# A change to a kernel

A Trainium2 kernel in Tile. Each change is traced through the code before it is run; then its result is given, and at the end why.

## The inputs

From the reference program:

~~~python
D_MODEL = 1024
BATCH = 1
SEQ = 256
DEPTH = 2
N_MIXERS = 2
N_POOL_GROUPS = 4
POOL_GROUP = D_MODEL // N_POOL_GROUPS
POOL_WINDOWS = (2, 4, 8, 16)
N_HEADS = 16
QK_NOPE = 64
QK_ROPE = 32
V_HEAD = 64
Q_LORA = D_MODEL // 4
KV_LORA = D_MODEL // 8
ROPE_THETA = 10000.0
D_FF = 11 * D_MODEL // 4
Q_BLOCK = 128
EPS = 1e-6
N_MOD = 9
N_POOL_LAYERS = (DEPTH + 1) // 2
N_MLA_LAYERS = DEPTH // 2
ATTN_SCALE = (QK_NOPE + QK_ROPE) ** -0.5
kernel_name = "hybrid_pool_mla_macaron_encoder"
_drawn_inputs = setup_inputs
def setup_inputs(seed: int = 0) -> dict:
    key = jax.random.key(seed)
    ks = jax.random.split(key, 20)
    n = jax.random.normal
    f32 = jnp.float32
    return {
        "x": n(ks[0], (BATCH, SEQ, D_MODEL), f32),
        "c": n(ks[1], (BATCH, D_MODEL), f32),
        "ada_w": n(ks[2], (DEPTH, D_MODEL, N_MOD * D_MODEL), f32) * (0.5 * D_MODEL ** -0.5),
        "ada_b": n(ks[3], (DEPTH, N_MOD * D_MODEL), f32) * 0.01,
        "norm_g": 1.0 + 0.05 * n(ks[4], (DEPTH, 6, D_MODEL), f32),
        "ffn_w_in": n(ks[5], (DEPTH, 2, D_MODEL, 2 * D_FF), f32) * D_MODEL ** -0.5,
        "ffn_w_out": n(ks[6], (DEPTH, 2, D_FF, D_MODEL), f32) * D_FF ** -0.5,
        "pool_w": n(ks[7], (N_POOL_LAYERS, N_POOL_GROUPS, POOL_GROUP, POOL_GROUP), f32) * POOL_GROUP ** -0.5,
        "pool_b": n(ks[8], (N_POOL_LAYERS, N_POOL_GROUPS, POOL_GROUP), f32) * 0.01,
        "pool_scale": 1.0 + 0.05 * n(ks[9], (N_POOL_LAYERS, D_MODEL), f32),
        "mla_w_in": n(ks[10], (N_MLA_LAYERS, D_MODEL, Q_LORA + KV_LORA + QK_ROPE), f32) * D_MODEL ** -0.5,
        "mla_q_norm": 1.0 + 0.05 * n(ks[11], (N_MLA_LAYERS, Q_LORA), f32),
        "mla_kv_norm": 1.0 + 0.05 * n(ks[12], (N_MLA_LAYERS, KV_LORA), f32),
        "mla_w_uq": n(ks[13], (N_MLA_LAYERS, Q_LORA, N_HEADS, QK_NOPE + QK_ROPE), f32) * Q_LORA ** -0.5,
        "mla_w_uk": n(ks[14], (N_MLA_LAYERS, KV_LORA, N_HEADS, QK_NOPE), f32) * KV_LORA ** -0.5,
        "mla_w_uv": n(ks[15], (N_MLA_LAYERS, KV_LORA, N_HEADS, V_HEAD), f32) * KV_LORA ** -0.5,
        "mla_w_o": n(ks[16], (N_MLA_LAYERS, N_HEADS * V_HEAD, D_MODEL), f32) * (N_HEADS * V_HEAD) ** -0.5,
    }
def setup_inputs(seed=0):
    import zlib
    import numpy as np
    out = dict(_drawn_inputs(seed))
    spreads = {}
    factors = {'pool_b': 4.215, 'mla_q_norm': 5.6}
    for name, (base, spread) in spreads.items():
        noise = np.random.default_rng([zlib.crc32(name.encode()), seed]).standard_normal(out[name].shape)
        drawn = base * np.exp(spread * noise) if base else spread * noise
        out[name] = __import__('jax').numpy.asarray(drawn.astype(out[name].dtype))
    for name, factor in factors.items():
        out[name] = (out[name] * factor).astype(out[name].dtype)
    return out
~~~

## The kernel

This version passes the check below. Parts that the changes do not touch are left out, as marked.

~~~python
import math
from contextlib import ExitStack
import numpy as np
import concourse.bass as bass
import concourse.tile as tile
from concourse import mybir
from concourse.masks import make_identity
from concourse._compat import with_exitstack
F32 = mybir.dt.float32
F32R = mybir.dt.float32r
AF = mybir.ActivationFunctionType
ALU = mybir.AluOpType
AX = mybir.AxisListType
P = 128
D = 1024
S = 256
NT = S // P
KD = D // P
DFF = 2816
CW = 256
# ... lines 21 to 23 left out
HEADS = 16
NG = 4
GW = D // NG
# ... lines 27 to 32 left out
def kernel_body(
# ... lines 34 to 53 left out
    qtab: bass.AP,
    ktab: bass.AP,
    out: bass.AP,
):
    nc = tc.nc
    PSUM = bass.MemoryType.PSUM
    cpool = ctx.enter_context(tc.tile_pool(name="const", bufs=1))
    hlp = ctx.enter_context(tc.tile_pool(name="hl", bufs=N_HL))
    rawp = ctx.enter_context(tc.tile_pool(name="raw", bufs=N_RAW))
    rowp = ctx.enter_context(tc.tile_pool(name="row", bufs=2))
    smallp = ctx.enter_context(tc.tile_pool(name="small", bufs=2))
    statp = ctx.enter_context(tc.tile_pool(name="stat", bufs=4))
    psum = ctx.enter_context(tc.tile_pool(name="psum", bufs=2, space=PSUM))
# ... lines 67 to 69 left out
        return rawp.tile([P, 2048], F32, tag="raw", name=name)
    def tr_tile(name):
        return psum.tile([P, 512], F32, tag="tr", name=name)
    def acc_tile(t, name):
        return [psum.tile([P, 512], F32, tag=f"acc{t}{hf}", name=f"{name}_{hf}", bufs=1) for hf in range(2)]
    def hT_tile(t, part, name):
        return rowp.tile([P, KD, P], F32R, tag=f"hT{part}{t}", name=name, bufs=1)
# ... lines 77 to 83 left out
    def warm(n, tag, bufs):
        scratch = psum.tile([P, 512], F32, tag=tag, name="warm", bufs=bufs)
        def more(n):
            for _ in range(n):
                nc.tensor.matmul(scratch[:, 0:P], lhsT=ident, rhs=ident, start=True, stop=True)
        more(n)
        return more
    c_col = cpool.tile([P, KD], F32, name="c_col")
    nc.sync.dma_start(c_col, c_in.rearrange("o (p k) -> p (o k)", k=KD))
    xt = [rowp.tile([P, D], F32, tag=f"x{t}", name=f"x{t}", bufs=1) for t in range(NT)]
    def load_x(t):
        nc.sync.dma_start(xt[t], x_in[0, t * P : (t + 1) * P, :])
    ident = cpool.tile([P, P], F32, name="ident")
    make_identity(nc, ident)
    ones = cpool.tile([P, P], F32, name="ones")
    nc.vector.memset(ones, 1.0)
    mhalf = cpool.tile([P, 1], F32, name="mhalf")
    nc.vector.memset(mhalf, -0.5)
    sc = cpool.tile([P, KD], F32, name="sc")
    nc.scalar.activation(sc, c_col, AF.Silu)
    cols = cpool.tile([P, 96 + 144 + 3], F32, name="cols")
# ... lines 105 to 107 left out
    def load_columns(parts, base):
        rows = rowp.tile([P, 512], F32, tag="bc", name="rows", bufs=4)[:, :P]
# ... lines 110 to 130 left out
    class Bulk:
        def __init__(self):
# ... lines 133 to 137 left out
            self.after = []
        def add(self, key, load, high, low):
            self.tasks.append((key, load, high, low))
# ... lines 141 to 161 left out
        def high(self, key):
            i = self.index(key)
            self.advance()
            assert i < self.loaded
            self.high_to(i)
        def high_part(self, key, a, b):
            assert self.tasks[self.highs][0] == key or a > 0
            self.advance()
            assert self.index(key) < self.loaded
            self.tasks[self.index(key)][2](a, b)
            if a == 0:
                self.highs += 1
        def low_part(self, key, a, b, last):
            i = self.index(key)
            self.tasks[i][3](a, b)
            if last:
                assert i == self.done
                self.done += 1
                self.advance()
        def until(self, key):
            i = self.index(key)
            while self.done <= i:
                self.step()
# ... lines 185 to 188 left out
        def finish_pe(self, n=99):
            self.after += [f() for f in self.fin[:n]]
            self.fin = self.fin[n:]
        def finish(self, n=99):
            self.finish_pe(n)
            for f in self.after:
                f()
            self.after = []
    bulk = Bulk()
    def split_work(name, st, put, width=2048):
        def high(lo_=0, hi_=width):
            if lo_ == 0:
                st.append(hl_tile(f"{name}H"))
            nc.scalar.copy(st[1][:, lo_:hi_], st[0][:, lo_:hi_])
# ... lines 203 to 210 left out
        return high, low
    mods = {}
    held = {}
    def ada_vector(layer, m, finish, hold=None, prefetch=None):
        st = {}
        wv = ada_w[layer].rearrange("(p k) n -> p k n", k=KD)
        def load(q):
            def go():
# ... lines 219 to 221 left out
                nc.sync.dma_start(
                    raw.rearrange("p (k n) -> p k n", k=2), wv[:, 2 * q : 2 * q + 2, m * D : (m + 1) * D]
# ... lines 224 to 226 left out
        def compute(q):
            def go(j0=0, j1=2):
                rv = st[q].rearrange("p (k n) -> p k n", k=2)
                if q == 0 and j0 == 0:
                    st["acc"] = rowp.tile([P, D], F32, tag="acc", name=f"aacc{layer}{m}", bufs=3)
# ... lines 232 to 234 left out
                if q == 3 and j1 == 2:
                    if hold is None:
                        bulk.fin += finish.parts(acc) if hasattr(finish, "parts") else [lambda: finish(acc)]
                    else:
                        held[hold] = lambda *banks: finish(acc, *banks)
            return go
        return [(("ada", layer, m, q), load(q), None, compute(q)) for q in range(4)]
    def ada_half(layer, m, hf, accs, pieces=(1, 1)):
        st = {}
        wv = ada_w[layer].rearrange("(p k) n -> p k n", k=KD)
        c0 = m * D + hf * 512
# ... lines 246 to 254 left out
        def compute(q):
            def go():
                rv = st.pop(q).rearrange("p (k n) -> p k n", k=4)
                if m not in accs:
                    accs[m] = rowp.tile([P, D], F32, tag="acc", name=f"aacc{layer}{m}", bufs=3)
# ... lines 260 to 271 left out
    def finish_cols(layer, m, js=range(KD)):
        def go(acc):
# ... lines 274 to 283 left out
            if (layer, m) not in mods:
                mods[layer, m] = cpool.tile([P, KD], F32, name=f"mod{layer}{m}")
            col = mods[layer, m][:, j0 : j0 + n]
            b = C_B + layer * 72 + m * KD + j0
            def after():
# ... lines 289 to 292 left out
            return after
        return go
    def shift_scale(layer, sub, hold=False):
        pieces = []
        for m in (3 * sub, 3 * sub + 1):
            pieces += ada_vector(layer, m, finish_cols(layer, m), (layer, m) if hold else None)
        return pieces
    def reduce_held(layer, m):
        return held.pop((layer, m))()
    def gate(layer, sub, hold=None):
        m = 3 * sub + 2
        rows = []
        def prefetch():
            for hf in range(2):
                for ap in (
                    ada_b[layer : layer + 1, m * D + hf * 512 : m * D + (hf + 1) * 512],
                    norm_g[layer, 2 * sub + 1 : 2 * sub + 2, hf * 512 : (hf + 1) * 512],
                ):
                    r = rowp.tile([P, 512], F32, tag="bc", name="bc", bufs=4)
                    nc.sync.dma_start(r, ap.to_broadcast([P, 512]))
                    rows.append(r)
        def half(acc, dst, hf, ps):
            nc.tensor.matmul(ps, lhsT=ones, rhs=acc[:, hf * 512 : (hf + 1) * 512], start=True, stop=True)
            def after():
# ... lines 317 to 321 left out
            return after
        def row_tile():
            mods[layer, m] = rowp.tile([P, D], F32, tag="G", name=f"G{layer}{sub}", bufs=1)
            return mods[layer, m]
        def finish(acc, banks):
            dst = row_tile()
            afters = [half(acc, dst, hf, banks[hf]) for hf in range(2)]
            def after(halves):
                for hf in halves:
                    afters[hf]()
            return after
# ... lines 333 to 347 left out
    def sumsq_half(ss, src, hf, scale):
        junk = rowp.tile([P, 512], mybir.dt.bfloat16, tag="junk", name="junk", bufs=1)
# ... lines 350 to 357 left out
    def post_norm(t, y, weight, G, early=(0, 1), ss=None):
        tmp = rowp.tile([P, D], F32, tag="xr", name=f"tmp{t}")
# ... lines 360 to 385 left out
    def pre_scale(t, r):
        xr = rowp.tile([P, D], F32, tag="xr", name=f"xr{t}")
        nc.scalar.activation(xr[:, 0:512], xt[t][:, 0:512], AF.Copy, scale=r)
        nc.vector.tensor_scalar(xr[:, 512:1024], xt[t][:, 512:1024], r, None, op0=ALU.mult)
        return xr
    def turn_half(t, hf, xr, ps=None):
        ps = tr_tile(f"ps_h{t}{hf}") if ps is None else ps
        for j in range(4):
            kk = hf * 4 + j
            nc.tensor.transpose(ps[:, j * P : (j + 1) * P], xr[:, kk * P : (kk + 1) * P], ident)
        return ps
    def mod_half(t, hf, ps, hT, layer, sub, on_act):
        A, B = mods[layer, 3 * sub + 1], mods[layer, 3 * sub]
        hh, hl = hT
        pv = ps.rearrange("p (j q) -> p j q", j=4)
        h = rowp.tile([P, 512], F32, tag="hs", name=f"hs{t}{hf}", bufs=4)
# ... lines 402 to 415 left out
        def high():
            if on_act:
                nc.vector.tensor_copy(hh[:, bsl, :], hv)
            else:
                nc.scalar.copy(hh[:, bsl, :], hv)
        def low():
            nc.vector.tensor_sub(hl[:, bsl, :], hv, hh[:, bsl, :].bitcast(F32))
        return high, low, h
    nop = lambda *a: None
    def new_hT(t):
        return hT_tile(t, "H", f"hTH{t}"), hT_tile(t, "L", f"hTL{t}")
    def pre(t, xr, layer, sub, mid=nop):
        hT = new_hT(t)
        h0, l0, _ = mod_half(t, 0, turn_half(t, 0, xr), hT, layer, sub, True)
        h1, l1, _ = mod_half(t, 1, turn_half(t, 1, xr), hT, layer, sub, False)
        mid()
        h0()
        h1()
        l0()
        l1()
        return hT
    class FFN:
# ... lines 438 to 492 left out
        def need_in(self, c, q):
            bulk.until(("wi", self.layer, self.fi, c, q))
        def high_in(self, c, q):
            bulk.high(("wi", self.layer, self.fi, c, q))
        def high_out(self, c):
            bulk.high(("wo", self.layer, self.fi, c))
        def need_out(self, c):
            bulk.until(("wo", self.layer, self.fi, c))
        def mm_in(self, ps, c, t, hT, ks):
            hh, hl = hT
# ... lines 503 to 505 left out
        def act(self, ps, c, t):
            sil = smallp.tile([P, CW], F32, tag="sil", name=f"sil{c}{t}")
            nc.scalar.activation(sil, ps[:, 0:CW], AF.Silu)
            g = smallp.tile([P, CW], F32, tag="g", name=f"g{c}{t}")
            nc.vector.tensor_mul(g, ps[:, CW : 2 * CW], sil)
            self.st[c, t] = g
        def inn(self, c, t, hT, mid=nop):
            ps = psum.tile([P, 512], F32, tag="in", name=f"in{c}{t}")
            self.mm_in(ps, c, t, hT, range(4))
            mid()
            self.mm_in(ps, c, t, hT, range(4, KD))
            return ps
        def tr(self, c, t):
# ... lines 519 to 522 left out
            gh = smallp.tile([P, 2, P], F32R, tag="gH", name=f"gH{c}{t}", bufs=3)
            gl = smallp.tile([P, 2, P], F32R, tag="gL", name=f"gL{c}{t}", bufs=3)
            split(gh, gl, ps[:, 0 : 2 * P].rearrange("p (a q) -> p a q", a=2))
            self.st[c, t] = (gh, gl)
        def outt(self, c, t, mid=nop):
            if t not in self.acc:
                self.acc[t] = acc_tile(t, f"acc{t}")
# ... lines 530 to 540 left out
            for i, (lhs, rhs, a, hf, f, l) in enumerate(parts):
                if i == 6:
                    mid()
# ... lines 544 to 546 left out
        def head(self, hT0, chain1):
            c1 = chain1()
            self.need_in(0, 1)
            ps = self.inn(0, 0, hT0)
# ... lines 551 to 557 left out
            bulk.low_part(wo0, 0, 1024, False)
            next(c1)
            bulk.low_part(wo0, 1024, 2048, True)
            ps = self.inn(1, 0, hT0)
            self.tr(0, 0)
            hT1 = next(c1)
# ... lines 564 to 566 left out
            ps = self.inn(0, 1, hT1, lambda: self.tr(1, 0))
# ... lines 568 to 570 left out
            ps = self.inn(1, 1, hT1)
# ... lines 572 to 575 left out
            return hT1
        def head_first(self, hT, h0, halves):
            pss = {}
            for c in range(3):
                if c > 0:
                    a = acc_tile(c - 1, f"first{c}")
                for t in range(NT):
# ... lines 583 to 588 left out
                    if c == 1:
                        self.mm_in(pss[c, t], c, t, hT[t], range(4))
                    next(halves)
            def rest(c, t):
                if c == 0:
                    hh, hl = hT[t]
# ... lines 595 to 601 left out
                else:
                    self.mm_in(pss[c, t], c, t, hT[t], range(4, KD))
# ... lines 604 to 612 left out
            self.act(pss[1, 0], 1, 0)
            self.need_out(0)
            rest(1, 1)
            self.tr(0, 1)
            self.act(pss[1, 1], 1, 1)
            rest(2, 0)
            self.tr(1, 0)
            self.act(pss[2, 0], 2, 0)
            self.need_out(1)
            self.outt(0, 0)
            self.tr(1, 1)
            rest(2, 1)
            self.act(pss[2, 1], 2, 1)
            self.need_in(3, 0)
            self.outt(1, 0)
            self.tr(2, 0)
            self.need_in(3, 1)
            self.outt(0, 1)
            self.outt(1, 1)
            self.pend_tr, self.pend_out = [(2, 1)], [(2, 0)]
        def unit(self, c, t, hT):
            summed = len(bulk.fin)
            ps = self.inn(c, t, hT)
            if t == 0:
                self.need_in(c + 1, 1)
                bulk.soft(1)
            else:
                self.need_out(c)
                bulk.soft(1)
            self.act(ps, c, t)
            self.tr(*self.pend_tr[0])
            self.pend_out.append(self.pend_tr.pop(0))
            self.pend_tr.append((c, t))
            if len(self.pend_out) > 1:
                self.outt(*self.pend_out.pop(0))
            bulk.finish(min(summed, 1))
        def body(self, c0, hT):
            for c in range(c0, NCH - 2):
                for t in range(NT):
                    self.unit(c, t, hT[t])
        def tail(self, hT, post0, pre0, after, next_weights, nxt=None, between=nop):
            c9, c10 = NCH - 2, NCH - 1
            self.unit(c9, 0, hT[0])
            self.need_out(c9)
            self.unit(c10, 0, hT[0])
            while len(self.pend_out) > 1:
                self.outt(*self.pend_out.pop(0))
            ps = self.inn(c9, 1, hT[1])
            self.need_out(c10)
            self.tr(c10, 0)
            self.act(ps, c9, 1)
            bulk.finish()
            self.outt(c9, 0)
            self.outt(c10, 0)
            next_weights()
            self.tr(c9, 1)
            ps = self.inn(c10, 1, hT[1])
            s2 = post0(self.acc[0])
            between()
            self.act(ps, c10, 1)
            if nxt is not None:
                bulk.high_part(nxt, 0, 1024)
            xr = after(s2)
            self.outt(c9, 1, lambda: self.tr(c10, 1))
            if nxt is not None:
                bulk.high_part(nxt, 1024, 2048)
            res = pre0(xr)
            self.outt(c10, 1)
            return res
    pool_st = {}
    def pool_task():
        st = []
        def load():
            raw = raw_tile("pw")
            nc.sync.dma_start(
                raw.rearrange("p (k n) -> p k n", n=GW), pool_w[0].rearrange("g (a p) n -> p (g a) n", p=P)
            )
            st.append(raw)
        def put(h, lo):
            pool_st["w"] = (h.rearrange("p (k n) -> p k n", k=KD), lo.rearrange("p (k n) -> p k n", k=KD))
        bulk.add(("pw",), load, *split_work("pw", st, put))
    def pool_consts():
        mx = hl_tile("mix", F32)
        nc.sync.dma_start(mx.rearrange("p (a n) -> p a n", a=NT), mix.rearrange("(a p) n -> p a n", p=P))
        bs = hl_tile("poolbs", F32)
        nc.sync.dma_start(bs[0:1, 0:D], pool_b[0:1].rearrange("l g n -> l (g n)"))
        nc.sync.dma_start(bs[:, D : 2 * D], pool_scale[0:1, :].to_broadcast([P, D]))
        pool_st.update(mix=mx.rearrange("p (a g n) -> p a g n", a=NT, g=NG), bs=bs, z=hl_tile("poolz", F32))
    def pool_map(t, hT):
        hh, hl = hT
        wh, wl = pool_st["w"]
        z = pool_st["z"][:, t * D : (t + 1) * D]
        copies = []
        for hf in range(2):
            ps = psum.tile([P, 512], F32, tag="in", name=f"z{t}{hf}")
            for g in range(2):
                for a in range(2):
                    k = hf * 4 + g * 2 + a
                    mm3(
# ... lines 712 to 717 left out
    def pool_bias(t):
        acc = acc_tile(t, f"accp{t}")
# ... lines 720 to 728 left out
    def pool_mix(acc, t, tt, groups=range(NG)):
        for g in groups:
            nc.tensor.matmul(
                acc[g // 2][:, (g % 2) * GW : (g % 2 + 1) * GW],
                lhsT=pool_st["mix"][:, tt, g, t * P : (t + 1) * P],
                rhs=pool_st["z"][:, tt * D + g * GW : tt * D + (g + 1) * GW],
                start=False,
                stop=tt == NT - 1 and g % 2 == 1,
            )
    def pool_scale_rows(t, acc, halves=(0, 1)):
        if "y" not in pool_st:
            pool_st["y"] = hl_tile("pooly", F32)
        y = pool_st["y"][:, t * D : (t + 1) * D]
        for hf in halves:
            sl = slice(hf * 512, (hf + 1) * 512)
            nc.vector.tensor_mul(y[:, sl], acc[hf], pool_st["bs"][:, D + hf * 512 : D + (hf + 1) * 512])
        return [y[:, 0:512], y[:, 512:1024]]
    mla = {}
    def mla_tasks():
# ... lines 748 to 756 left out
        for q in range(2):
            add(
                f"mwi{q}",
                lambda raw, q=q: nc.sync.dma_start(
                    raw[:, :n_in].rearrange("p (k n) -> p k n", k=4), wv[:, 4 * q : 4 * q + 4, :]
                ),
                n_in,
                lambda h, lo, q=q: mla.__setitem__(
                    ("win", q),
                    (
                        h[:, :n_in].rearrange("p (k n) -> p k n", k=4),
                        lo[:, :n_in].rearrange("p (k n) -> p k n", k=4),
                    ),
                ),
            )
        def fill_ukv(raw):
            nc.sync.dma_start(raw[:, 0:1024], mla_w_uk)
            nc.sync.dma_start(raw[:, 1024:2048], mla_w_uv)
        add("mukv", fill_ukv, 2048, lambda h, lo: mla.__setitem__("ukv", (h, lo)))
        for q in range(2):
            add(
                f"muq{q}",
                lambda raw, q=q: nc.sync.dma_start(raw, mla_w_uq[q * P : (q + 1) * P, :]),
                2048,
                lambda h, lo, q=q: mla.__setitem__(("uq", q), (h, lo)),
            )
        wov = mla_w_o.rearrange("(j p) d -> p j d", p=P)
        for q in range(4):
            add(
                f"mwo{q}",
                lambda raw, q=q: nc.sync.dma_start(
                    raw.rearrange("p (j d) -> p j d", j=2), wov[:, 2 * q : 2 * q + 2, :]
                ),
                2048,
                lambda h, lo, q=q: mla.__setitem__(
                    ("wo", q), (h.rearrange("p (j d) -> p j d", j=2), lo.rearrange("p (j d) -> p j d", j=2))
# ... lines 793 to 803 stand in the diff
        for k in range(KD):
            wh, wl = mla["win", k // 4]
            mm3(ps[:, :WIN_COLS], hh[:, k, :], hl[:, k, :], wh[:, k % 4, :], wl[:, k % 4, :], k == 0, k == KD - 1)
        return ps
    def mla_latents_sq(t, ps):
        junk = rowp.tile([P, 512], mybir.dt.bfloat16, tag="junk", name="junk", bufs=1)
        ss = statp.tile([P, 2], F32, tag="ss", name="ss")
        nc.scalar.activation(junk[:, :QL], ps[:, :QL], AF.Square, scale=QL**-0.5, accum_out=ss[:, 0:1])
        nc.scalar.activation(junk[:, :KVL], ps[:, QL : QL + KVL], AF.Square, scale=KVL**-0.5, accum_out=ss[:, 1:2])
        cn = rowp.tile([P, 512], F32, tag="hs", name=f"cn{t}", bufs=4)
        kr = statp.tile([P, 64], F32, tag="kr", name="kr", bufs=2)
        nc.vector.tensor_mul(kr, ps[:, QL + KVL : WIN_COLS], mla["ktab"][:, t, :])
        nc.vector.tensor_add(
            cn[:, QL + KVL : 512].rearrange("p (r n) -> p r n", r=4),
            kr[:, 0:32].unsqueeze(1).to_broadcast([P, 4, 32]),
            kr[:, 32:64].unsqueeze(1).to_broadcast([P, 4, 32]),
        )
        return ss, cn
    def mla_latents_norm(t, ps, ss, cn):
        ms = statp.tile([P, 2], F32, tag="ms2", name="ms2")
        nc.vector.tensor_scalar(ms, ss, EPS, None, op0=ALU.add)
        r = statp.tile([P, 2], F32, tag="r2", name="r2")
        nc.gpsimd.tensor_tensor(r, ms, mhalf.to_broadcast([P, 2]), op=ALU.pow)
        def scale():
            nc.vector.tensor_scalar(cn[:, :QL], ps[:, :QL], r[:, 0:1], None, op0=ALU.mult)
            nc.scalar.activation(cn[:, QL : QL + KVL], ps[:, QL : QL + KVL], AF.Copy, scale=r[:, 1:2])
        return scale
    def mla_latT(t, cn):
        if t == 0:
            lats = [rowp.tile([P, D], F32R, tag="acc", name=f"latT{i}", bufs=3) for i in range(2)]
            mla["latT"] = lats
        lq, lk = mla["latT"]
        ts = slice(t * P, (t + 1) * P)
        cqh = lq[:, 0:512].rearrange("p (k q) -> p k q", k=2)
        cql = lq[:, 512:1024].rearrange("p (k q) -> p k q", k=2)
        ckh, ckl = lk[:, 0:256], lk[:, 256:512]
        krh, krl = lk[:, 512:768], lk[:, 768:1024]
        pt = tr_tile(f"ps_lat{t}")
        for j in (2, 3, 0, 1):
            nc.tensor.transpose(pt[:, j * P : (j + 1) * P], cn[:, j * P : (j + 1) * P], ident)
        cs = rowp.tile([P, 512], F32, tag="hs", name=f"cs{t}", bufs=4)
        nc.vector.tensor_mul(
            cs[:, : 3 * P].rearrange("p (j q) -> p j q", j=3),
            pt[:, : 3 * P].rearrange("p (j q) -> p j q", j=3),
            cols[:, C_Q : C_Q + 3].unsqueeze(2).to_broadcast([P, 3, P]),
        )
        split(ckh[:, ts], ckl[:, ts], cs[:, 2 * P : 3 * P])
        split(krh[:, ts], krl[:, ts], pt[:, 3 * P :])
        split(cqh[:, :, ts], cql[:, :, ts], cs[:, : 2 * P].rearrange("p (k q) -> p k q", k=2))
        mla.update(cq=(cqh, cql), ck=(ckh, ckl), kr=(krh, krl))
    def mla_values(t):
        ckh, ckl = mla["ck"]
        uh, ul = mla["ukv"]
        ts = slice(t * P, (t + 1) * P)
        v = rowp.tile([P, D], F32, tag=f"hTH{t}", name=f"v{t}", bufs=1)
        mla["v", t] = v
        copies = []
        pss = acc_tile(1, f"v{t}")
# ... lines 862 to 869 left out
    def preload(func):
        t = statp.tile([P, 1], F32, tag="preload", name="preload")
        nc.scalar.activation(t, mhalf, func)
    def mla_heads(during):
        cqh, cql = mla["cq"]
        ckh, ckl = mla["ck"]
        uh, ul = mla["ukv"]
        kt = [
            rowp.tile([P, KD, P], F32R, tag=f"hTL{s}", name=f"kT{s}", bufs=1)
# ... lines 879 to 882 left out
        def rotary_keys(s):
            for x, kr_x in enumerate(mla["kr"]):
                nc.vector.tensor_copy(kt[s][64:128, 0, x, :], kr_x[64:128, :].bitcast(F32))
                nc.scalar.copy(kt[s][0:64, 1, x, :], kr_x[0:64, :].bitcast(F32))
        oTh = hl_tile("oTH").rearrange("p (j q) -> p j q", j=KD)
        oTl = hl_tile("oTL").rearrange("p (j q) -> p j q", j=KD)
        mla["o"] = (oTh, oTl)
        accs = {}
        st = {}
        LATE = HEADS - 3
        def att(i, h):
            if i not in accs:
                accs[i] = acc_tile(i, f"att{i}")
            return accs[i][h % 2]
        def pe_k(h):
            pr = h // 2
            ps = tr_tile(f"ps_k{pr}")
            wsl = slice(pr * P, (pr + 1) * P)
            mm3(ps[:, :S], uh[:, wsl], ul[:, wsl], ckh, ckl, True, True)
            st["k", pr] = ps
        def k_high(h):
            pr, s = h // 2, (h // 2) % 2
            for o in range(2):
                b = slice(o * 64, o * 64 + 64)
                nc.scalar.copy(kt[s][b, o, 0, :], st["k", pr][b, :S])
        def k_low(h):
            pr, s = h // 2, (h // 2) % 2
            ps = st.pop(("k", pr))
            for o in range(2):
                b = slice(o * 64, o * 64 + 64)
                nc.vector.tensor_sub(kt[s][b, o, 1, :], ps[b, :S], kt[s][b, o, 0, :].bitcast(F32))
        def pe_q(h):
            ps = tr_tile(f"ps_q{h}")
            wsl = slice(h * P, (h + 1) * P)
            for k in range(2):
                wh, wl = mla["uq", k]
                mm3(ps[:, :S], wh[:, wsl], wl[:, wsl], cqh[:, k, :], cql[:, k, :], k == 0, k == 1)
# ... lines 920 to 926 stand in the diff
            nc.scalar.copy(qh, st["q", h])
            st["qh", h] = qh
        def q_low(h):
            ql = smallp.tile([P, S], F32R, tag="gL", name=f"ql{h}", bufs=3)
            nc.vector.tensor_sub(ql, st["q", h], st["qh", h].bitcast(F32))
            st["q", h] = (st.pop(("qh", h)), ql)
        def pe_s(h):
            s = (h // 2) % 2
            qh, ql = st.pop(("q", h))
            ps = psum.tile([P, 512], F32, tag="in", name=f"s{h}")
            for t in range(NT):
                ts = slice(t * P, (t + 1) * P)
                mm3(
                    ps[:, t * S : (t + 1) * S], qh[:, ts], ql[:, ts], kt[s][:, h % 2, 0, :], kt[s][:, h % 2, 1, :],
                    True, True,
                )
            st["s", h] = ps
        def s_max(h):
            nm = statp.tile([P, 2], F32, tag="nm", name=f"nm{h}")
            nc.vector.reduce_max(nm, st["s", h].rearrange("p (t k) -> p t k", t=2), axis=AX.X, negate=True)
            st["nm", h] = nm
        def s_exp(h):
            ps, nm = st.pop(("s", h)), st.pop(("nm", h))
            p = rowp.tile([P, 512], F32, tag="bc", name=f"p{h}", bufs=4)
            sm = statp.tile([P, 2], F32, tag="sm", name=f"sm{h}")
            for t in range(NT):
                nc.scalar.activation(
                    p[:, t * S : (t + 1) * S], ps[:, t * S : (t + 1) * S], AF.Exp, bias=nm[:, t : t + 1],
                    accum_out=sm[:, t : t + 1],
                )
            st["p", h] = (p, sm)
        def p_norm(h):
            p, sm = st["p", h]
            rs = statp.tile([P, 2], F32, tag="rs", name=f"rs{h}")
            nc.vector.reciprocal(rs, sm)
            nc.scalar.activation(p[:, 0:S], p[:, 0:S], AF.Copy, scale=rs[:, 0:1])
            nc.vector.tensor_scalar(p[:, S : 2 * S], p[:, S : 2 * S], rs[:, 1:2], None, op0=ALU.mult)
            st["p", h] = p
        def pe_pt(h):
            p = st.pop(("p", h))
            ps = att(0, h) if h < LATE else tr_tile(f"pt{h}")
            pv = ps.rearrange("p (k q) -> p k q", k=2)
            for kk in range(2):
                for t in range(NT):
                    nc.tensor.transpose(
                        pv[:, kk, t * P : (t + 1) * P], p[:, t * S + kk * P : t * S + (kk + 1) * P], ident
                    )
            st["pt", h] = ps
        def pt_copy(h):
            pT = rowp.tile([P, 2, S], F32, tag="xr", name=f"pT{h}")
            nc.scalar.copy(pT, st.pop(("pt", h)).rearrange("p (k q) -> p k q", k=2))
            st["pT", h] = pT
        def pe_pv(h):
            pT = st.pop(("pT", h))
            pr = h // 2
            ps = att(1, h)[:, 0:S] if h < LATE else psum.tile([P, 512], F32, tag="in", name=f"pv{h}")[:, 0:S]
            for kk in range(2):
                nc.tensor.matmul(
                    ps, lhsT=mla["v", kk][:, pr * P : (pr + 1) * P], rhs=pT[:, kk, :], start=kk == 0, stop=kk == 1
                )
            st["o", h] = ps
        def o_high(h):
            b = slice((h % 2) * 64, (h % 2) * 64 + 64)
# ... lines 990 to 993 left out
        def on(i, lag, f):
            if 0 <= i - lag < HEADS:
                f(i - lag)
        even = lambda f: (lambda h: f(h) if h % 2 == 0 else None)
        for i in range(HEADS + 7):
# ... lines 999 to 1017 left out
    def mla_out(t, acc, js):
        oTh, oTl = mla["o"]
        ts = slice(t * P, (t + 1) * P)
        for j in js:
            wh, wl = mla["wo", j // 2]
# ... lines 1023 to 1032 left out
                        start=f,
                        stop=l,
                    )
    f0, f2, f3, f5 = FFN(0, 0), FFN(0, 1), FFN(1, 0), FFN(1, 1)
    accs = {}
    first = ada_half(0, 0, 0, accs) + ada_half(0, 1, 0, accs, (1, 2))
    with_load = lambda t, f: (t[0], lambda: (t[1](), f()), *t[2:])
    first[1] = with_load(first[1], lambda: load_x(0))
    first[2] = with_load(first[2], lambda: load_x(1))
    h01, h11 = ada_half(0, 0, 1, accs), ada_half(0, 1, 1, accs, (1, 2))
    first += [f0.task_in_whole(0, 0), h01[0], f0.task_in(1, 0), h01[1], *h11, f0.task_in_whole(2, 0)]
    ss1 = shift_scale(0, 1)
    first += [f0.task_in(0, 1), ss1[0], f0.task_in(1, 1), ss1[1], f0.task_in(2, 1), f0.task_out(0)]
    first += [ss1[2], f0.task_out(1), ss1[3], f0.task_in(3, 0), f0.task_in(3, 1)]
    for t_ in first:
        bulk.add(*t_)
    ss2 = shift_scale(0, 2, True)
    f0.plan(ss1[4:] + gate(0, 0) + ss2[:4] + gate(0, 1, hold="pool") + ss2[4:6], first_chunk=4, extra_out=2)
    pool_task()
    for t_ in ss2[6:]:
        bulk.add(*t_)
    f2.plan(gate(0, 2) + shift_scale(1, 0) + shift_scale(1, 1))
    f3.plan(gate(1, 0) + shift_scale(1, 2) + gate(1, 1, hold="mla"))
    mla_tasks()
    f5.plan(gate(1, 2))
    def first_rstd(t):
        s2 = statp.tile([P, 2], F32, tag="ss", name="s2")
        for hf in range(2):
            sumsq_half(s2, xt[t][:, hf * 512 : (hf + 1) * 512], hf, 1.0 / 32.0)
        return s2
    def chain1_of(y, weight, G, layer, sub, ss=None):
        def gen():
            r = post_norm(1, y, weight, G, ss=ss)
            yield
            s2 = post_add(1, y, r, G)
            yield
            xr = pre_xr(1, s2)
            yield
            yield pre(1, xr, layer, sub)
        return gen
    def ffn(f, hT0, chain1, layer, sub, nlayer, nsub, next_weights, nxt=None):
        hT1 = f.head(hT0, chain1)
        f.body(2, [hT0, hT1])
        return ffn_tail(f, [hT0, hT1], layer, sub, nlayer, nsub, next_weights, nxt)
    def ffn_tail(f, hT, layer, sub, nlayer, nsub, next_weights, nxt=None, between=nop):
        G = lambda: mods[layer, 3 * sub + 2]
        return f.tail(
            hT,
            lambda acc: post(0, acc, 0.5, G()),
            lambda xr: pre(0, xr, nlayer, nsub),
            lambda s2: pre_xr(0, s2),
            next_weights,
            nxt,
            between,
        )
    bulk.until(("adah", 0, 0, 1))
    turn_g()
    turn_b()
    bulk.finish_pe()
    s20 = first_rstd(0)
    xr0 = pre_xr(0, s20)
    bulk.until(("adah", 1, 0, 0))
    bulk.finish()
    s21 = first_rstd(1)
    xr1 = pre_xr(1, s21)
    hT = [new_hT(0), new_hT(1)]
    turned = [turn_half(0, 0, xr0)]
    warm(6, "acc11", 1)
    turned += [turn_half(1, 0, xr1, psum.tile([P, 512], F32, tag="acc10", name="ps_h10", bufs=1))]
    warm(4, "acc11", 1)
    bulk.until(("adah", 1, 0, 1))
    bulk.finish()
    parts = [mod_half(t, 0, ps, hT[t], 0, 0, t == 1) for t, ps in enumerate(turned)]
    def first_halves():
        bulk.until(("adah", 0, 1, 0))
        yield
        for high, low, _ in parts:
            high()
            low()
        bulk.until(("wi", 0, 0, 1, 0))
        yield
        bulk.until(("adah", 0, 1, 1))
        bulk.finish()
        late = [turn_half(0, 1, xr0)]
        yield
        yield
        bulk.until(("adah", 1, 1, 1))
        f0.high_in(0, 1)
        bulk.finish()
        late += [turn_half(1, 1, xr1)]
        late = [mod_half(t, 1, ps, hT[t], 0, 0, t == 0) for t, ps in enumerate(late)]
        for high, _, _ in late:
            high()
        for _, low, _ in late:
# ... lines 1127 to 1129 left out
    f0.head_first(hT, [p[2] for p in parts], first_halves())
    turn_late = load_columns_late()
    f0.unit(3, 0, hT[0])
    f0.unit(3, 1, hT[1])
    turn_late()
    f0.body(4, hT)
    def to_pool():
        bulk.until(("pw",))
    ada_late = ("ada", 0, 7, 2)
    hT0 = ffn_tail(f0, hT, 0, 0, 0, 1, to_pool, between=lambda: bulk.low_part(ada_late, 0, 1, False))
    pool_consts()
    acc1 = f0.acc[1]
    z0 = pool_map(0, hT0)
    r = post_norm(1, acc1, 0.5, mods[0, 2])
    for dst, src in z0:
        nc.scalar.copy(dst, src)
    s2 = post_add(1, acc1, r, mods[0, 2])
    rows_of_gate = held["pool"]([psum.tile([P, 512], F32, tag="in", name=f"ps_row{hf}") for hf in range(2)])
    rows_of_gate([0])
    accp0 = pool_bias(0)
    pool_mix(accp0, 0, 0)
    xr = pre_xr(1, s2)
    rows_of_gate([1])
    bulk.low_part(ada_late, 1, 2, True)
    hT1 = pre(1, xr, 0, 1)
    accp1 = pool_bias(1)
    (dst0, src0), (dst1, src1) = pool_map(1, hT1)
    bulk.until(("ada", 0, 7, 3))
    f2.high_in(0, 0)
    nc.scalar.copy(dst0, src0)
    nc.scalar.copy(dst1, src1)
    f2.need_in(0, 0)
    f2.high_in(0, 1)
    pool_mix(accp1, 1, 0, (0, 1))
    pool_mix(accp0, 0, 1)
    pool_mix(accp1, 1, 0, (2, 3))
    pool_mix(accp1, 1, 1)
    more = warm(0, "in", 2)
    after = [reduce_held(0, 6)]
    more(2)
    after += [reduce_held(0, 7)]
    more(6)
    y0 = pool_scale_rows(0, accp0)
    r = post_norm(0, y0, 1.0, mods[0, 5], (0,))
    s2 = post_add(0, y0, r, mods[0, 5])
    y1 = pool_scale_rows(1, accp1, (0,))
    xr = pre_xr(0, s2)
    pool_scale_rows(1, accp1, (1,))
    ss = post_sq(y1, 1.0)
    for f in after:
        f()
    wi01 = ("wi", 0, 1, 0, 1)
    bulk.low_part(wi01, 0, 1024, False)
    hT0 = pre(0, xr, 0, 2)
    bulk.low_part(wi01, 1024, 2048, True)
    more(6)
    def next_f3():
        f3.need_in(0, 1)
    hT0 = ffn(f2, hT0, chain1_of(y1, 1.0, mods[0, 5], 0, 2, ss), 0, 2, 1, 0, next_f3, ("wi", 1, 0, 1, 0))
    def next_mla():
        bulk.until(("mwi1",))
        mla_consts()
# ... lines 1192 to 1197 stand in the diff
    bulk.low_part(("mukv",), 1024, 2048, False)
    xr = pre_xr(1, s2)
# ... lines 1200 to 1206 stand in the diff
    bulk.high_part(("muq1",), 0, 1024)
    bulk.low_part(("mukv",), 0, 1024, True)
    bulk.low_part(("muq0",), 0, 1024, False)
# ... lines 1210 to 1215 stand in the diff
        f()
# ... lines 1217 to 1234 stand in the diff
                bulk.low_part((f"mwo{m}",), last * 512, last * 512 + 512, last == 3)
            if i < 14:
                bulk.high_part((f"mwo{n}",), piece * 512, piece * 512 + 512)
        elif i in (HEADS, HEADS + 1):
            a = (i - HEADS) * 1024
            bulk.high_part(("mwo2",), a, a + 1024)
# ... lines 1241 to 1251 stand in the diff
    mla_heads(during)
    acc0 = out_acc[0]
    mla_out(0, acc0, range(7, 8))
    f5.need_in(0, 0)
    r = post_norm(0, acc0, 1.0, mods[1, 5])
    s2 = post_add(0, acc0, r, mods[1, 5])
    acc1 = acc_tile(1, "accm1")
    mla_out(1, acc1, range(0, 6))
    f5.high_in(0, 1)
    xr = pre_xr(0, s2)
    hT0 = pre(0, xr, 1, 2)
    f5.need_in(0, 1)
    mla_out(1, acc1, range(6, 8))
    hT1 = f5.head(hT0, chain1_of(acc1, 1.0, mods[1, 5], 1, 2))
    f5.body(2, [hT0, hT1])
    f5.tail([hT0, hT1], lambda acc: post(0, acc, 0.5, mods[1, 8], True), nop, nop, nop)
    post(1, f5.acc[1], 0.5, mods[1, 8], True)
def _shape_constants():
    f = np.float32
    t = np.arange(S)
    mix = np.zeros((S, NG, S), f)
    for g, w in enumerate((2, 4, 8, 16)):
        hi = np.clip(t + w // 2, 0, S)
        lo = np.clip(t - w // 2, 0, S)
        inside = (t[:, None] >= lo[None, :]) & (t[:, None] < hi[None, :])
        mix[:, g, :] = inside / (hi - lo)[None, :].astype(f) - np.eye(S, dtype=f)
    inv = (1.0 / (10000.0 ** (np.arange(0, 32, 2, dtype=f) / f(32)))).astype(f)
    ang = np.arange(S, dtype=f)[:, None] * inv[None, :]
    cos, sin = np.cos(ang).astype(f), np.sin(ang).astype(f)
    ktab = np.concatenate([cos, cos, -sin, sin], axis=1).reshape(NT, P, 64).transpose(1, 0, 2)
    rope = np.concatenate([cos, cos, -sin, sin], axis=1).T
    one = np.ones((64, S), f)
    scale = f(96.0**-0.5)
    qtab = np.stack([np.concatenate([one, rope]), np.concatenate([rope, one])], axis=1) * scale
    return (
        np.ascontiguousarray(mix.reshape(S, NG * S)),
        np.ascontiguousarray(qtab.astype(f)),
        np.ascontiguousarray(ktab),
    )
_INS = [
    "x", "c", "ada_w", "ada_b", "norm_g", "ffn_w_in", "ffn_w_out", "pool_w", "pool_b", "pool_scale",
    "mla_w_in", "mla_q_norm", "mla_kv_norm", "mla_w_uq", "mla_w_uk", "mla_w_uv", "mla_w_o",
    "mix", "qtab", "ktab",
]
def kernel(**inputs):
# ... lines 1297 to 1300 left out
    host["mix"], host["qtab"], host["ktab"] = _shape_constants()
# ... lines 1302 to 1308 left out
    host["mla_w_uq"] = even.reshape(QL, HEADS * P)
    host["mla_w_uk"] = host["mla_w_uk"][0].reshape(KVL, D)
    host["mla_w_uv"] = host["mla_w_uv"][0].reshape(KVL, D)
# ... lines 1312 to 1320 left out
    args.append(nc.dram_tensor("out_0_dram", (1, S, D), F32, kind="ExternalOutput").ap())
# ... lines 1322 to 1325 left out
~~~

## The check

Each version is built for the chip and then run in the instruction-level simulator with its race detector on. The run must end, and the outputs must be finite and agree with the reference within bounds. A version can fail by a data race, a semaphore race, a deadlock, NaN or inf, wrong values, a read of memory that it has not written, or a refusal by the build. The simulator fills memory that was never written with NaN and refuses most reads of bytes that still belong to an earlier tile. Tile gives a tile its slot at its first write; tiles of one tag take their slots in the order in which the code first writes them, while other ready work may be reordered; a deadlock over slots is found when the kernel is built. The race detector takes semaphore waits and drains, with what follows from them, as order. Queue order serves between TensorE's matmuls and transposes, except in the row-tile case below; on another engine it does not order a compute instruction's write after an earlier compute instruction's read, whatever the distance. It also counts as data races, when nothing orders them, two engines on one PSUM bank and 32-partition quadrant, reads included; two matmuls from different row tiles of one tiling mode into one bank and quadrant; and two Pool instructions in which different Q7 cores both read or both write the same 16 partitions, the cores being counted from each operand's start partition. A wait on an engine's compute instruction covers its earlier compute instructions. Most reads of SBUF or PSUM bytes last written under another tensor's name are refused, padding included.

## Change 1, to the kernel above

~~~diff
--- before.py
+++ after.py
@@ -793,11 +793,12 @@
                 ),
             )
     def mla_consts():
-        tabs = rowp.tile([P, D], F32, tag="acc", name="tabs", bufs=3)
-        mla["qtab"] = tabs[:, 0 : 2 * S].rearrange("p (a n) -> p a n", a=2)
-        mla["ktab"] = tabs[:, 2 * S : 2 * S + NT * 64].rearrange("p (a n) -> p a n", a=NT)
-        nc.sync.dma_start(mla["qtab"], qtab)
+        mla["ktab"] = cpool.tile([P, NT, 64], F32, name="ktabs")
         nc.sync.dma_start(mla["ktab"], ktab)
+    def mla_query_consts():
+        mla["qtab"] = [smallp.tile([P, S], F32, tag="sil", name=f"qtab{a}") for a in range(2)]
+        for a in range(2):
+            nc.sync.dma_start(mla["qtab"][a], qtab[:, a, :])
     def mla_latents(t, hT):
         hh, hl = hT
         ps = psum.tile([P, 512], F32, tag="in", name=f"lat{t}")
@@ -920,7 +921,7 @@
             st["q", h] = ps
         def q_mod(h):
             qm = smallp.tile([P, S], F32, tag="g", name=f"qm{h}")
-            nc.vector.tensor_mul(qm, st["q", h][:, :S], mla["qtab"][:, h % 2, :])
+            nc.vector.tensor_mul(qm, st["q", h][:, :S], mla["qtab"][h % 2])
             st["q", h] = qm
         def q_high(h):
             qh = smallp.tile([P, S], F32R, tag="gH", name=f"qh{h}", bufs=3)
@@ -1192,6 +1193,7 @@
     hT0 = ffn(f3, hT0, chain1_of(f2.acc[1], 0.5, mods[0, 8], 1, 0), 1, 0, 1, 1, next_mla)
     acc1 = f3.acc[1]
     lat0 = mla_latents(0, hT0)
+    mla_query_consts()
     r = post_norm(1, acc1, 0.5, mods[1, 2])
     bulk.high(("mukv",))
     s2 = post_add(1, acc1, r, mods[1, 2])
@@ -1200,7 +1202,6 @@
     ss0, cn0 = mla_latents_sq(0, lat0)
     scale0 = mla_latents_norm(0, lat0, ss0, cn0)
     hT1 = pre(1, xr, 1, 1, scale0)
-    rows_of_gate = held["mla"](acc_tile(0, "gate_rows"))
     preload(AF.Exp)
     mla_latT(0, cn0)
     bulk.high(("muq0",))
@@ -1210,6 +1211,7 @@
     bulk.low_part(("muq1",), 0, 1024, False)
     lat1 = mla_latents(1, hT1)
     copies = mla_values(0)
+    more = warm(0, "in", 2)
     ss1, cn1 = mla_latents_sq(1, lat1)
     scale1 = mla_latents_norm(1, lat1, ss1, cn1)
     for f in copies:
@@ -1217,18 +1219,17 @@
     scale1()
     bulk.high_part(("muq1",), 1024, 2048)
     mla_latT(1, cn1)
+    more(0)
     out_acc = {}
     def during(i):
-        if i == 0:
+        if i == 1:
             out_acc["v"] = mla_values(1)
-        elif i == 1:
+        elif i == 2:
             for f in out_acc.pop("v"):
                 f()
-        elif i in (2, 3):
-            rows_of_gate([i - 2])
         elif i in (4, 5):
             bulk.low_part((f"muq{i - 4}",), 1024, 2048, True)
-        elif i < 15:
+        elif 6 <= i < 15:
             n, piece = divmod(i - 6, 4)
             if i > 6:
                 m, last = divmod(i - 7, 4)
@@ -1241,11 +1242,14 @@
             if a > 0:
                 bulk.low_part(("mwo2",), 0, 1024, False)
         elif i == HEADS + 2:
+            out_acc["gate"] = held["mla"](acc_tile(1, "gate_rows"))
             out_acc[0] = acc_tile(0, "accm0")
             mla_out(0, out_acc[0], range(0, 4))
             bulk.low_part(("mwo2",), 1024, 2048, True)
+            out_acc["gate"]([0])
         elif i == HEADS + 3:
             bulk.until(("mwo3",))
+            out_acc["gate"]([1])
         elif i == HEADS + 5:
             mla_out(0, out_acc[0], range(4, 7))
             preload(AF.Silu)
~~~

### Trace

1. The diff, in order.
 - `mla_consts`: the `tabs` tile (tag "acc", 3 slots) goes. `ktabs` [128, 2, 64] F32 joins the const pool, 512 bytes per partition.
 - `mla_query_consts`: two [128, 256] F32 tiles of tag "sil" (smallp, 2 slots), filled by two DMAs.
 - `q_mod`: reads `mla["qtab"][h % 2]`.
 - A call of `mla_query_consts()` after `mla_latents(0, hT0)`.
 - `held["mla"](acc_tile(0, "gate_rows"))` is removed before the heads.
 - `more = warm(0, "in", 2)` and later `more(0)` are added.
 - `during`: `mla_values(1)` moves from i = 0 to 1, its copies from 1 to 2, and `rows_of_gate` leaves i = 2, 3. The last branch becomes `6 <= i < 15`.
 - At i = HEADS + 2 = 18 the gate is summed into `acc_tile(1, "gate_rows")` and half 0 finished; half 1 at i = 19.

2. Are the query tables written, legal and in shape? `qtab` stacks two [128, 256] arrays on axis 1, giving [128, 2, 256], so `qtab[:, a, :]` is [128, 256] with a contiguous row. The tile is [P, S] with S = 256. `q_mod` multiplies `st["q", h][:, :S]` in PSUM by one SBUF tile, so only one PSUM input. Each DMA is issued before any `q_mod`, under the same tile name.

3. Do the "sil" slots suffice? CW = 256, so each slot holds 1024 bytes and the table fits exactly. The last earlier user is f3's `act(ps, c10, 1)` in `tail`, whose reader is the `tensor_mul` to "g", already in the code by then. The next user is `act` in `f5.head`, after `mla_heads`, when all sixteen `q_mod` reads are behind it. Two tables, two slots, no third claimant between.

4. `ktabs`: written by one DMA in `mla_consts`, read in `mla_latents_sq` as `mla["ktab"][:, t, :]`, [128, 64], matching `kr`. Growth is 512 bytes; the pool totals cannot be formed from the printed lines.

5. `warm(0, "in", 2)` calls `psum.tile` and issues no matmul; `more(0)` issues none either. With no first write the tile never takes a slot. Harmless to "in".

6. Tag "acc": the sum of gate (1, 1) is now held through the heads. `latT0` and `latT1` take two more slots, three of three. `tabs` used to hold one, and its removal makes the room. The next claimant is gate (1, 2) in `f5.plan`, queued after the `mwo` tasks. `bulk.until(("mwo3",))` is at i = 19, after the held sum's matmuls are written at i = 18. No cycle on this tag.

7. `during` by hand. i = 0 falls through every branch. i = 1 runs `mla_values(1)` on tags acc10 and acc11; i = 2 runs its copies. i = 3 does nothing, and i = 6 gives `divmod(0, 4)` = (0, 0), as before. `mla["v", 1]` must exist before `pe_pv(0)`. The lags of the stages are in left-out lines 999 to 1017; `pe_pv(0)` stands at the end of a chain k, q, s, exp, norm, pt, copy, and cannot sensibly be at i < 1.

8. Gate banks. `acc_tile(1, "gate_rows")` takes acc10 and acc11, one slot each. Their preceding tile is `accs[1]` of `att(1, h)`, written and read for h < LATE = 13. The gate tile gets its banks only after `pe_pv(12)` and the reads of its output. At i = 18 that is satisfied if `pe_pv(12)` itself can run. The following tile of these tags is `accm1`, after the heads.

9. What else does the held gate keep? `gate` has a `prefetch` that makes four tiles: for each of two halves, `ada_b` and `norm_g`, each `rowp.tile([P, 512], F32, tag="bc", name="bc", bufs=4)`, filled by DMA and appended to `rows`. That is all four slots of "bc". Who reads them? The `after` inside `half` (lines 317 to 321 left out) is the only place that can consume `rows` for the held form: the printed `finish(acc, banks)` calls `half` and nothing that loads. Before the change those readers came at i = 2 and 3. Now they come at i = 18 and 19.

10. Does another tile of "bc" fall between? Yes: `s_exp` has `p = rowp.tile([P, 512], F32, tag="bc", name=f"p{h}", bufs=4)`. There is one per head, sixteen in all, thirteen of which (h = 0 to 12) must pass before acc10 and acc11 are free for the gate.

11. When is the prefetch issued? `ada_vector(..., hold=None, prefetch=None)` takes it as a parameter, and its call is in left-out lines, 219 to 221 or 224 to 226 of `load` being the natural place; 333 to 347 are unseen too. If `load` calls it, it is issued with gate (1, 1)'s weight loads, which precede `mwi1` in the bulk order, and `next_mla` runs `bulk.until(("mwi1",))` in f3's tail. The four rows are then written before any head. A call deferred to the held finish would avoid this, but the printed `finish` has none and the name speaks against it.

12. Follow the wait. Slots of "bc": row b0, row g0, row b1, row g1. `s_exp(0)` writes `p0`, the fifth tile, and needs b0 released.
 - b0's release needs `out_acc["gate"]([0])`, a read of `gate_rows`.
 - `gate_rows` needs acc10, held by `accs[1]`.
 - `accs[1]` is released after `pe_pv(12)`, which needs `pT12`, hence `p12`, hence a "bc" slot.
 - First writes of a tag keep code order, so `p12` comes after `p0`, and `gate_rows` comes after `att1`.

 Reordering cannot help: the gate's matmuls depend on a bank that the heads must first give back. `p0` waits for b0 and b0 waits for `p12`: a closed cycle.

13. Step 6 looked only at the "acc" tag; the sum has room, but the row constants belonging to the same gate do not. Tag "G" has one slot, `mods[1, 2]` until `post_add(1, ...)` at the latest, which precedes the heads, so `row_tile` at i = 18 closes. `mods[1, 5]` exists before `post_norm(0, acc0, ...)`.

14. Neighbours at i = 18: the gate writes banks of t = 1, `mla_out(0, ...)` banks of t = 0, different banks, and the vector reads of the gate follow the matmuls through the tile dependency. Late heads use `tr_tile` and "in" for h >= 13, so they do not ask for acc10 or acc11. No race stands out.

15. Weighing. Shapes, "sil", "acc" and banks close. The one fault is the "bc" slots: four prefetched rows kept until i = 18 while sixteen `p` tiles need the same four slots, with a cycle through acc10 and acc11. It would be met while the kernel is built, ahead of any value comparison. The unseen place where `prefetch` is called is the remaining doubt. The forecast is a slot deadlock.

Verdict before the run: it deadlocks (chance of passing: 14 in 100).

### Result

The version deadlocked.

~~~text
DeadlockException: Deadlock detected!
Tile mwo2_5386 (needed by I-5387, InstDMACopy from kernel.py::787) is waiting for a slot of tag 'raw' of pool 'raw' (bufs=4); all of that tag's slots are held by muq0_4860, muq1_4901, mwo0_4907, mwo1_5151.
Tile p0_5299 (needed by I-5301, InstActivation from kernel.py::954) is waiting for a slot of tag 'bc' of pool 'row' (bufs=4); all of that tag's slots are held by bc_4592, bc_4594, bc_4596, bc_4598.
If the tiles on a line above must be live at the same time, raise bufs= for their tag or give some of them another tag.
  line 1326, in kernel: with _tile.TileContext(nc) as tc, tc.manual_schedule():
~~~

## Trying a fix

Step 12 found this cycle. The message's bc_4592, bc_4594, bc_4596 and bc_4598 are its four gate rows, and p0_5299 is its fifth claimant. The mwo2_5386 line likely follows from it, since muq0_4860 and muq1_4901 stay in "raw" until the stalled heads reach `during(4)` and `during(5)`.

~~~diff
--- before.py
+++ after.py
@@ -303,5 +303,7 @@
         m = 3 * sub + 2
         rows = []
-        def prefetch():
+        def prefetch(late=False):
+            if hold == "mla" and not late:
+                return
             for hf in range(2):
                 for ap in (
@@ -309,5 +311,5 @@
                     norm_g[layer, 2 * sub + 1 : 2 * sub + 2, hf * 512 : (hf + 1) * 512],
                 ):
-                    r = rowp.tile([P, 512], F32, tag="bc", name="bc", bufs=4)
+                    r = rowp.tile([P, 512], F32, tag="hs" if late else "bc", name="bc", bufs=4)
                     nc.sync.dma_start(r, ap.to_broadcast([P, 512]))
                     rows.append(r)
@@ -325,4 +327,6 @@
             return mods[layer, m]
         def finish(acc, banks):
+            if hold == "mla":
+                prefetch(True)
             dst = row_tile()
             afters = [half(acc, dst, hf, banks[hf]) for hf in range(2)]
~~~

The "mla" rows are now loaded at i = 18, into the four "hs" slots, whose printed users `cn1` and `cs1` end before the heads and whose next is `pre(0, xr, 1, 2)`. The sixteen `p` tiles keep "bc", and no space is added. Left-out heads lines might use "hs", and `pe_pv(12)` or its readers might stand after `during(18)`, which would close a second cycle through acc10. That order is the main risk. Chance of passing: 72 in 100.

The patched version passed the check.

The run confirms that with the "mla" rows out of "bc" the build finds no slot cycle, and the values hold; it was not run on a chip. The patch cures the fault and keeps the late gate, giving up the early row load. Besides "`cn1` and `cs1`", `cn0`, `cs0` and `h` in `mod_half` are printed users of "hs". The forecast's feared second cycle did not show.

## Why change 1 failed

A slot returns only after the last use of its tile, and by the check's text tiles of one tag are first written in code order. Before the change `rows_of_gate([i - 2])` used the rows at i = 2 and 3, with sums in banks taken by `acc_tile(0, "gate_rows")` before the heads, so the reader at i = 2 did not have to wait for a `p` tile.

On a chip. The build stops while the instructions are being ordered, so no program exists and nothing reaches a chip.

The trace in hindsight. Steps 9 to 12 decided it, and the cause is the one reported. Step 11 rested on left-out lines for the place where `prefetch` is called, and step 9 on unseen readers; the message settles that the rows were live when `p0` asked. The patched version, which only moves the row loads to i = 18 and to tag "hs", bears the cycle out.

Step 1 calls `6 <= i < 15` the last branch of `during`, but the branches on `HEADS` follow it; nothing rests on this. In steps 8 and 10 the thirteen heads hold for acc10 and acc11 together: `accs[i][h % 2]` gives acc11 to odd heads, the last below `LATE` = 13 being 11, so the cycle runs through acc10. The trace did not foresee the "raw" line.

To carry over. When the use of a held result is moved later, list every tile its closure keeps, prefetched constants included. For each one's tag, check that no tile which needs one of the kept slots must be written before the moved reader can run, whether that reader waits for it directly or through another tag.
